# A change to a kernel

A Trainium2 kernel in Tile for eight cores. Each change is traced through the code before it is run; then its result is given, and at the end why.

## The inputs

From the reference program:

~~~python
D_MODEL = 1024
BATCH = 1
SEQ = 256
DEPTH = 1
D_MIX = D_MODEL
ATTN_WIDTH = D_MIX // 2
CONV_WIDTH = D_MIX - ATTN_WIDTH
N_HEADS = 8
HEAD_DIM = ATTN_WIDTH // N_HEADS
CONV_KERNEL = 31
MOBA_BLOCK = 256
MOBA_TOPK = 3
Q_CHUNK = 64
ROPE_THETA = 10000.0
D_FF = -(-8 * D_MODEL // (3 * 256)) * 256
EPS = 1e-6
D_IN = 3 * ATTN_WIDTH + 2 * CONV_WIDTH
kernel_name = "hymba_conformer_moba_swiglu"
_drawn_inputs = setup_float32
def setup_float32(seed: int = 0) -> dict:
    key = jax.random.key(0)
    ks = jax.random.split(key, 16)
    f32 = jnp.float32
    L = DEPTH
    def nrm(k, shape, scale):
        return jax.random.normal(k, shape, f32) * scale
    return {
        "x": jax.random.normal(ks[0], (BATCH, SEQ, D_MODEL), f32),
        "norm1_g": 1.0 + nrm(ks[1], (L, D_MODEL), 0.02),
        "w_in": nrm(ks[2], (L, D_MODEL, D_IN), D_MODEL ** -0.5),
        "glu_b": nrm(ks[3], (L, 2 * CONV_WIDTH), 0.02),
        "q_norm_g": 1.0 + nrm(ks[4], (L, HEAD_DIM), 0.02),
        "k_norm_g": 1.0 + nrm(ks[5], (L, HEAD_DIM), 0.02),
        "dw_w": nrm(ks[6], (L, CONV_KERNEL, CONV_WIDTH), CONV_KERNEL ** -0.5),
        "dw_b": nrm(ks[7], (L, CONV_WIDTH), 0.02),
        "conv_ln_g": 1.0 + nrm(ks[8], (L, CONV_WIDTH), 0.02),
        "conv_ln_b": nrm(ks[9], (L, CONV_WIDTH), 0.02),
        "w_out": nrm(ks[10], (L, D_MIX, D_MODEL), D_MIX ** -0.5),
        "norm2_g": 1.0 + nrm(ks[11], (L, D_MODEL), 0.02),
        "w_gate": nrm(ks[12], (L, D_MODEL, D_FF), D_MODEL ** -0.5),
        "w_up": nrm(ks[13], (L, D_MODEL, D_FF), D_MODEL ** -0.5),
        "w_down": nrm(ks[14], (L, D_FF, D_MODEL), D_FF ** -0.5),
    }
def setup_float32(seed=0):
    import zlib
    import numpy as np
    out = dict(_drawn_inputs(seed))
    spreads = {}
    factors = {'norm1_g': 4.977,
     'glu_b': 6.43,
     'q_norm_g': 8.0,
     'k_norm_g': 8.0,
     'dw_b': 9.299,
     'conv_ln_g': 19.186,
     'conv_ln_b': 19.161,
     'norm2_g': 4.096}
    for name, (base, spread) in spreads.items():
        noise = np.random.default_rng([zlib.crc32(name.encode()), seed]).standard_normal(out[name].shape)
        drawn = base * np.exp(spread * noise) if base else spread * noise
        out[name] = __import__('jax').numpy.asarray(drawn.astype(out[name].dtype))
    for name, factor in factors.items():
        out[name] = (out[name] * factor).astype(out[name].dtype)
    return out
def setup_inputs():
    return {k: jnp.asarray(v).astype(jnp.bfloat16) for k, v in setup_float32(0).items()}
~~~

## The kernel

This version passes the check below.

~~~python
import numpy as np
from concourse import mybir
import concourse.bass as bass
F32 = mybir.dt.float32
BF = mybir.dt.bfloat16
ALU = mybir.AluOpType
ACTF = mybir.ActivationFunctionType
AX = mybir.AxisListType
G = [list(range(8))]
ALLAX = ("core_a", "core_b", "hbm")
def input_shard_spec():
    return {
        "w_out": (None, None, ALLAX),
        "w_gate": (None, None, ALLAX),
        "w_up": (None, None, ALLAX),
        "w_down": (None, None, ALLAX),
        "dw_w": (None, None, ALLAX),
        "dw_b": (None, ALLAX),
        "conv_ln_g": (None, ALLAX),
        "conv_ln_b": (None, ALLAX),
        "norm2_g": (None, ALLAX),
    }
def _consts():
    pos = np.arange(256, dtype=np.float32)
    inv = (10000.0 ** (-np.arange(0, 64, 2, dtype=np.float32) / 64)).astype(np.float32)
    ang = pos[:, None] * inv[None, :]
    cos, sin = np.cos(ang), np.sin(ang)
    tab = np.stack([cos, -sin, sin], 1).reshape(2, 128, 3, 32).transpose(1, 0, 2, 3)
    return tab.reshape(128, 192)
def kernel(tc, ins, outs):
    nc = tc.nc
    cs_d = nc.inline_tensor(_consts(), name="c_cs")
    x = ins["x"][0]
    out = outs[0][0]
    w_in = ins["w_in"][0]
    sync = mybir.DependencyInfo(mybir.DependencyClass.Sync, mybir.DependencyReason.DATA)
    def after(later, earlier):
        tc.add_manual_dep(later.ins, earlier.ins.name, sync, reason="load placement")
    with tc.sbuf_pool(name="sb", bufs=1) as sb, tc.psum_pool(name="ps", bufs=1) as ps, \
            nc.allow_non_contiguous_dma(reason="column slices"):
        T = lambda shape, dt, name: sb.tile(shape, dt, name=name)
        def P(shape, dt, name, tag):
            return ps.tile(shape, dt, name=name, tag=tag, bufs=4 if tag == "mm" else 2)
        stg = T([128, 8, 4], F32, "stg")
        SP = ((0, 64), (64, 64), (128, 128))
        mix = [T([128, 8, n], BF, f"mix{q}") for q, (_, n) in enumerate(SP)]
        h2 = [T([128, 8, 128], BF, f"h2_{t}") for t in range(2)]
        s2g = [T([128, 8, 1], F32, f"s2g{t}") for t in range(2)]
        ag = [[T([128, w, 128], BF, f"ag{t}{f}") for f, w in enumerate((8, 8, 6))] for t in range(2)]
        y = [T([128, 8, 128], BF, f"y{t}") for t in range(2)]
        shared = [stg] + s2g + mix + h2 + ag[0] + ag[1] + y
        xh = [T([128, 2, 512], BF, f"xh{c}") for c in range(2)]
        g1n = T([8, 128], BF, "g1n")
        win = [T([128, 8, 64], BF, f"win{b}") for b in range(5)]
        cs = T([128, 192], F32, "cs")
        gqk = T([128, 2, 64], BF, "gqk")
        dwn = T([31, 64], BF, "dwn")
        glun = T([2, 64], BF, "glun")
        dwbn = T([1, 64], BF, "dwbn")
        lnn = T([2, 64], BF, "lnn")
        g2n = T([1, 128], BF, "g2n")
        x_own = T([128, 2, 128], BF, "x_own")
        wout = T([128, 8, 128], BF, "wout")
        wg = T([128, 8, 352], BF, "wg")
        wu = T([128, 8, 352], BF, "wu")
        wd = T([128, 22, 128], BF, "wd")
        xr = x.rearrange("(t p) f -> p t f", p=128)
        wv = w_in.rearrange("(k p) (b f) -> p k b f", p=128, f=512)
        with tc.manual_schedule(), \
                tc.collective(replica_groups=G, shared_outs=[t[:] for t in shared], sems=14) as cc:
            sem_st, *sem_q, sem_y0, sem_ya, sem_y1 = cc.sems
            sem_m, sem_h, sem_s, sem_f = sem_q[0:3], sem_q[3:5], sem_q[5:3:-1], sem_q[6:10]
            def loads(items):
                done, todo, group = {}, [], []
                for k, (eng, tile, o, i) in enumerate(items):
                    if not isinstance(eng, tuple):
                        if group:
                            done[(s, 16 * len(group))] = group
                        s, group = tc.alloc_semaphore(f"ld_{tile.name}"), []
                    group.append(tile[:])
                    todo.append((eng[0] if isinstance(eng, tuple) else eng, o, i, s))
                done[(s, 16 * len(group))] = group
                with tc.tile_critical(done=done):
                    for eng, o, i, s in todo:
                        eng.dma_start(out=o, in_=i).then_inc(s, 16)
            def gather(dst, src, sem, pattern="R p f -> S p R f", **sizes):
                inc = cc.remote_dma_broadcast_einops(dst, src, remote_sem=sem, repeat=pattern, strict_dest=False,
                                                      sizes=sizes or None)
                cc.wait_inc(sem, inc, acquire=[dst])
            dum = T([128, 512], BF, "dum")
            nc.vector.memset(dum[:], 0.0)
            junk = T([1, 4], F32, "junk")
            nc.scalar.preload_act_table(ACTF.Exp)
            nc.scalar.dma_start(out=g1n[:], in_=ins["norm1_g"][0].rearrange("(k f) -> k f", f=128))
            for c in range(2):
                nc.sync.dma_start(out=xh[c][:], in_=xr[:, :, c * 512:(c + 1) * 512])
            nc.sync.dma_start(out=dwn[:], in_=ins["dw_w"][0])
            apid = nc.scalar.partition_id()
            for b in (4, 3):
                nc.scalar.dma_start(out=win[b][:], in_=wv[:, :, b, bass.ds(apid * 64, 64)])
            spid = nc.sync.partition_id()
            glu2 = ins["glu_b"][0].rearrange("(u f) -> u f", u=2)[:, bass.ds(spid * 64, 64)]
            wl = [(nc.sync, win[b], win[b][:], wv[:, :, b, bass.ds(spid * 64, 64)]) for b in range(3)]
            nc.sync.dma_start(out=glun[:], in_=glu2)
            nc.sync.dma_start(out=win[0][:], in_=wv[:, :, 0, bass.ds(spid * 64, 64)])
            loads(wl[1:2] + [((nc.sync,), dwbn, dwbn[:], ins["dw_b"][:, :])] + wl[2:3])
            nc.sync.dma_start(out=g2n[:], in_=ins["norm2_g"][:, :])
            for i, n in enumerate(("conv_ln_g", "conv_ln_b")):
                nc.sync.dma_start(out=lnn[i:i + 1, :], in_=ins[n][:, :])
            onesf = T([128, 128], F32, "ones")
            nc.gpsimd.memset(onesf[:], 1.0)
            ident = T([128, 128], BF, "ident")
            nc.gpsimd.affine_select(out=ident[:], in_=onesf[:], pattern=[[-1, 128]], compare_op=ALU.is_equal,
                                    fill=0.0, base=0, channel_multiplier=1)
            nc.gpsimd.dma_start(out=cs[:], in_=cs_d[:, :])
            for i, n in enumerate(("q_norm_g", "k_norm_g")):
                nc.gpsimd.dma_start(out=gqk[:, i, :], in_=ins[n][0].partition_broadcast(128))
            mask = T([128, 256], BF, "mask")
            nc.vector.memset(mask[:], 0.0)
            nc.gpsimd.affine_select(out=mask[:, 128:256], in_=mask[:, 0:128], pattern=[[-1, 128]],
                                    compare_op=ALU.is_ge, fill=-1e30, base=0, channel_multiplier=1)
            hsh = T([128, 288], BF, "hsh")
            nc.vector.memset(hsh[:, 0:30], 0.0)
            nc.vector.memset(hsh[:, 285:288], 0.0)
            mhalf = T([128, 4], F32, "mhalf")
            nc.vector.memset(mhalf[:], -0.5)
            onecb = T([128, 1], BF, "onecb")
            nc.vector.memset(onecb[:], 1.0)
            onesr = T([1, 128], BF, "onesr")
            nc.vector.memset(onesr[:], 1.0)
            identf = T([128, 128], F32, "identf")
            nc.vector.tensor_copy(identf[:], ident[:])
            ident2 = T([128, 64], BF, "ident2")
            for h in range(2):
                hs = slice(64 * h, 64 * h + 64)
                nc.vector.tensor_copy(ident2[hs, :], ident[hs, hs])
            part512 = T([128, 64], F32, "part512")
            nc.vector.memset(part512[:], 1.0 / 512)
            eps8 = T([128, 8], F32, "eps8")
            nc.vector.memset(eps8[:], 1e-6 / 8)
            warm = [0]
            def dummies(n, wp=None, tag="sm"):
                if wp is None:
                    warm[0] += 1
                    wp = P([128, 512], F32, f"warm{warm[0]}", tag)[:]
                for _ in range(n):
                    nc.tensor.matmul(wp, lhsT=dum[:, 0:128], rhs=dum[:], start=True, stop=True)
            nc.sync.dma_start(out=x_own[:], in_=xr[:, :, bass.ds(spid * 128, 128)])
            wov = ins["w_out"][0].rearrange("(s r p) f -> s p r f", s=2, p=64)
            for s in range(2):
                nc.sync.dma_start(out=wout[64 * s:64 * s + 64], in_=wov[s])
            wgv = ins["w_gate"][0].rearrange("(k p) f -> p k f", p=128)
            wuv = ins["w_up"][0].rearrange("(k p) f -> p k f", p=128)
            nc.sync.dma_start(out=wg[:, 0:4], in_=wgv[:, 0:4])
            w0 = P([128, 512], F32, "w0", "mm")[:]
            dummies(5, w0)
            ssx = T([128, 2, 2], F32, "ssx")
            sqj = T([128, 2, 512], BF, "sqj")
            sqk = T([128, 2, 512], BF, "sqk")
            def squares(c):
                nc.scalar.activation(out=sqj[:, c], in_=xh[c][:, 0, :], func=ACTF.Square, scale=1.0 / 32,
                                     accum_out=ssx[:, 0, c:c + 1])
                nc.vector.scalar_tensor_tensor(out=sqk[:, c], in0=xh[c][:, 1, :], scalar=1.0 / 1024, in1=xh[c][:, 1, :],
                                               op0=ALU.mult, op1=ALU.mult, accum_out=ssx[:, 1, c:c + 1])
            g1p = P([128, 8], BF, "g1p", "sm")
            nc.tensor.transpose(g1p[:], g1n[:], ident[0:8, 0:8])
            sc1 = T([128, 8], F32, "sc1")
            xgT = T([128, 8, 256], BF, "xgT")
            xts = {}
            def xT(k):
                xts[k] = P([128, 2, 128], BF, f"xt{k}", {2: "sm", 3: "mm", 4: "mm", 5: "mm", 7: "sm"}.get(k, "xt"))[:]
                for t in range(2):
                    nc.tensor.transpose(xts[k][:, t, :], xh[k // 4][:, t, (k % 4) * 128:(k % 4) * 128 + 128], ident[:])
            def xev(k, eng):
                src = xts[k].rearrange("p t f -> p (t f)")
                if eng == "v":
                    nc.vector.tensor_scalar(out=xgT[:, k, :], in0=src, scalar1=sc1[:, k:k + 1], scalar2=None,
                                            op0=ALU.mult)
                else:
                    nc.scalar.activation(out=xgT[:, k, :], in_=src, func=ACTF.Copy, scale=sc1[:, k:k + 1])
            v1t = P([128, 16], F32, "v1t", "sm")
            v1p = v1t[:]
            squares(0)
            nc.vector.tensor_copy(sc1[:], g1p[:])
            xT(0)
            dummies(1, w0)
            xT(1)
            xT(2)
            xev(0, "v")
            squares(1)
            xT(3)
            xev(1, "v")
            msx = T([128, 2], F32, "msx")
            nc.vector.scalar_tensor_tensor(out=msx[:], in0=ssx[:, :, 0], scalar=1e-6, in1=ssx[:, :, 1], op0=ALU.add,
                                           op1=ALU.add)
            rsx = T([128, 2], F32, "rsx")
            nc.gpsimd.tensor_tensor(out=rsx[:], in0=msx[:], in1=mhalf[:, 0:2], op=ALU.pow)
            xT(4)
            xT(5)
            for h in range(2):
                hs = slice(64 * h, 64 * h + 64)
                nc.tensor.matmul(v1t[hs, :], lhsT=dwn[:], rhs=ident[0:31, h:h + 31:2], start=True, stop=True)
            sc2 = T([128, 16], F32, "sc2")
            xev(2, "s")
            xev(3, "s")
            nc.vector.tensor_copy(sc2[:], v1p)
            dg = T([128, 16, 64], BF, "dg")
            nc.gpsimd.tensor_tensor(out=dg[:], in0=ident2[:].unsqueeze(1).to_broadcast([128, 16, 64]),
                                    in1=sc2[:].unsqueeze(2).to_broadcast([128, 16, 64]), op=ALU.mult)
            xT(6)
            xT(7)
            xev(4, "v")
            xev(5, "s")
            xev(6, "v")
            xev(7, "s")
            rbp = P([128, 128], F32, "rbp", "sm")
            rbc = T([128, 128], F32, "rbc")
            ga = {u: P([128, 128], F32, f"ga{u}", "mm")[:] for u in (4, 3)}
            for u in (4, 3):
                for k in range(8):
                    for t in range(2):
                        nc.tensor.matmul(ga[u][64 * t:64 * t + 64, :], lhsT=win[u][:, k, :],
                                         rhs=xgT[:, k, t * 128:(t + 1) * 128], start=(k == 0), stop=(k == 7))
                if u == 4:
                    for t in range(2):
                        nc.tensor.matmul(rbp[64 * t:64 * t + 64, :], lhsT=rsx[:, t:t + 1].to_broadcast([128, 64]),
                                         rhs=identf[:], start=True, stop=True)
                    v1q = P([128, 2], F32, "v1q", "sm")
                    for h in range(2):
                        nc.tensor.matmul(v1q[64 * h:64 * h + 64, :], lhsT=glun[:], rhs=ident[0:2, 0:2], start=True,
                                         stop=True)
            nc.vector.tensor_copy(rbc[:], rbp[:])
            glc = T([128, 2], F32, "glc")
            nc.scalar.mul(glc[:], v1q[:], 0.5)
            hgg, hglua = glc[:, 1:2], glc[:, 0:1]
            gsv = T([128, 128], F32, "gsv")
            nc.vector.tensor_tensor(out=gsv[:], in0=ga[4], in1=rbc[:], op=ALU.mult)
            th = T([128, 128], F32, "th")
            nc.scalar.activation(out=th[:], in_=gsv[:], func=ACTF.Tanh, scale=0.5, bias=hgg)
            asv = T([128, 128], F32, "asv")
            nc.vector.tensor_tensor(out=asv[:], in0=ga[3], in1=rbc[:], op=ALU.mult)
            as2 = T([128, 128], F32, "as2")
            nc.vector.tensor_scalar(out=as2[:], in0=asv[:], scalar1=0.5, scalar2=hglua, op0=ALU.mult, op1=ALU.add)
            for t, o in ((0, 30), (1, 157)):
                hs = slice(64 * t, 64 * t + 64)
                nc.vector.scalar_tensor_tensor(out=hsh[hs, o:o + 128], in0=th[hs], scalar=1.0, in1=as2[hs],
                                               op0=ALU.add, op1=ALU.mult)
            nc.vector.tensor_copy(hsh[64:128, 29:157], hsh[0:64, 30:158])
            nc.vector.tensor_copy(hsh[0:64, 158:286], hsh[64:128, 157:285])
            At = T([128, 2, 4, 32], F32, "At")
            Bt = T([128, 2, 2, 2, 32], F32, "Bt")
            tabs = cs[:, 0:192].rearrange("p (t c d) -> p t c d", t=2, c=3)
            g4 = gqk.rearrange("p i (s d) -> p (i s) d", s=2)
            nc.gpsimd.tensor_tensor(out=At[:], in0=tabs[:, :, 0, :].unsqueeze(2).to_broadcast([128, 2, 4, 32]),
                                    in1=g4.unsqueeze(1).to_broadcast([128, 2, 4, 32]), op=ALU.mult)
            for s in range(2):
                nc.gpsimd.tensor_tensor(out=Bt[:, :, :, s, :],
                                        in0=tabs[:, :, 1 + s, :].unsqueeze(2).to_broadcast([128, 2, 2, 32]),
                                        in1=gqk[:, :, 32 - 32 * s:64 - 32 * s].unsqueeze(1).to_broadcast([128, 2, 2, 32]),
                                        op=ALU.mult)
            qk = P([128, 2, 2, 64], F32, "qk", "mm")[:]
            for i in range(2):
                for t in range(2):
                    for k in range(8):
                        nc.tensor.matmul(qk[:, t, i, :], lhsT=xgT[:, k, t * 128:(t + 1) * 128], rhs=win[i][:, k, :],
                                         start=(k == 0), stop=(k == 7))
            v2p = P([128, 4], F32, "v2p", "sm")
            nc.tensor.matmul(v2p[64:128, 0:2], lhsT=lnn[:], rhs=ident[0:2, 0:2], start=True, stop=True)
            nc.tensor.matmul(v2p[:, 3:4], lhsT=g2n[:], rhs=ident[0:1, 0:1], start=True, stop=True)
            cv = [P([128, 64], F32, f"cv{t}", "xt")[:] for t in range(2)]
            for t in range(2):
                nc.tensor.matmul(cv[t], lhsT=onesr[:], rhs=dwbn[:], start=True, stop=False)
                for j in range(16):
                    nc.tensor.matmul(cv[t], lhsT=hsh[:, 2 * j + 128 * t:2 * j + 128 * t + 128], rhs=dg[:, j, :],
                                     start=False, stop=(j == 15))
            sq2 = T([128, 4, 64], F32, "sq2")
            nc.scalar.activation(out=sq2[:], in_=qk.rearrange("p t i d -> p (t i) d"), func=ACTF.Square)
            ssq = T([128, 2, 2], F32, "ssq")
            nc.vector.tensor_reduce(out=ssq[:].rearrange("p i t -> p t i"),
                                    in_=sq2[:].rearrange("p (t i) d -> p t i d", t=2), axis=AX.X, op=ALU.add)
            m1 = T([128, 2, 2, 64], F32, "m1")
            nc.vector.tensor_tensor(out=m1[:].rearrange("p t i d -> p t (i d)"),
                                    in0=qk.rearrange("p t i d -> p t (i d)"),
                                    in1=At[:].rearrange("p t a d -> p t (a d)"), op=ALU.mult)
            y4 = T([128, 2, 2], F32, "y4")
            nc.vector.scalar_tensor_tensor(out=y4[:], in0=msx[:].unsqueeze(1).to_broadcast([128, 2, 2]), scalar=64e-6,
                                           in1=ssq[:], op0=ALU.mult, op1=ALU.add)
            m2 = T([128, 2, 2, 2, 32], F32, "m2")
            qkh = qk.rearrange("p t i (s d) -> p t i s d", s=2)
            for s_ in range(2):
                nc.vector.tensor_tensor(out=m2[:, :, :, s_, :], in0=qkh[:, :, :, 1 - s_, :], in1=Bt[:, :, :, s_, :],
                                        op=ALU.mult)
            r4 = T([128, 2, 2], F32, "r4")
            nc.gpsimd.tensor_tensor(out=r4[:, 1, :], in0=y4[:, 1, :], in1=mhalf[:, 0:2], op=ALU.pow)
            rk = T([128, 2, 64], F32, "rk")
            qkb = T([128, 2, 2, 64], BF, "qkb")
            m2f = m2[:].rearrange("p t i s d -> p t i (s d)")
            nc.gpsimd.tensor_tensor(out=rk[:], in0=m1[:, :, 1, :], in1=m2f[:, :, 1, :], op=ALU.add)
            nc.gpsimd.tensor_tensor(out=r4[:, 0, :], in0=y4[:, 0, :], in1=mhalf[:, 2:4], op=ALU.pow)
            hln = T([128, 2], F32, "hln")
            nc.scalar.mul(hln[64:128, :], v2p[64:128, 0:2], 0.5)
            g2 = T([128, 1], F32, "g2")
            nc.scalar.copy(g2[:], v2p[:, 3:4])
            s4 = T([128, 2, 2], F32, "s4")
            csq = T([128, 2, 64], F32, "csq")
            cvs = T([128, 2, 64], F32, "cvs")
            for t in range(2):
                nc.vector.scalar_tensor_tensor(out=cvs[:, t, :], in0=cv[t], scalar=1.0, in1=part512[:], op0=ALU.mult,
                                               op1=ALU.mult, accum_out=s4[:, 0, t:t + 1])
                if t == 0:
                    nc.vector.tensor_tensor(out=qkb[:, :, 0, :], in0=m1[:, :, 0, :], in1=m2f[:, :, 0, :], op=ALU.add)
                sti = nc.vector.scalar_tensor_tensor(out=csq[:, t, :], in0=cvs[:, t, :], scalar=512.0, in1=cvs[:, t, :],
                                               op0=ALU.mult, op1=ALU.mult, accum_out=s4[:, 1, t:t + 1])
            v_ps = P([128, 2, 64], F32, "v_ps", "mm")
            for t in range(2):
                for k in range(8):
                    nc.tensor.matmul(v_ps[:, t, :], lhsT=xgT[:, k, t * 128:(t + 1) * 128], rhs=win[2][:, k, :],
                                     start=(k == 0), stop=(k == 7))
            gather(stg[:], s4[:].rearrange("p a t -> p (a t)"), sem_st)
            ld = nc.sync.dma_start(out=wg[:, 4:8], in_=wgv[:, 4:8])
            after(ld, sti)
            nc.sync.dma_start(out=wu[:, 0:4], in_=wuv[:, 0:4])
            nc.sync.dma_start(out=wu[:, 4:8], in_=wuv[:, 4:8])
            wdv = ins["w_down"][0].rearrange("(p j) f -> p j f", j=22)
            for t in range(2):
                nc.vector.tensor_scalar(out=qkb[:, t, 1, :], in0=rk[:, t, :], scalar1=r4[:, 1, t:t + 1], scalar2=8.0,
                                        op0=ALU.mult, op1=ALU.mult)
            v_sb = T([128, 2, 64], BF, "v_sb")
            def v_scale(t):
                nc.scalar.activation(out=v_sb[:, t, :], in_=v_ps[:, t, :], func=ACTF.Copy, scale=rsx[:, t:t + 1])
            qkT = [T([64, 256], BF, f"qkT{i}") for i in range(2)]
            s_ps = [P([128, 256], F32, f"s{t}", "mm") for t in range(2)]
            for i in range(2):
                tq = P([64, 256], BF, f"tq{i}", "sm")
                for t in range(2):
                    nc.tensor.transpose(tq[:, t * 128:(t + 1) * 128], qkb[:, t, i, :], ident[:])
                nc.scalar.copy(qkT[i][:], tq[:])
                if i == 0:
                    v_scale(0)
            v_scale(1)
            for t in range(2):
                n = 128 * (t + 1)
                nc.tensor.matmul(s_ps[t][:, 0:n], lhsT=ident[:], rhs=mask[:, 256 - n:256], start=True, stop=False)
            for t in range(2):
                n = 128 * (t + 1)
                nc.tensor.matmul(s_ps[t][:, 0:n], lhsT=qkT[0][:, t * 128:(t + 1) * 128], rhs=qkT[1][:, 0:n],
                                 start=False, stop=True)
            dummies(4, tag="mm")
            nm = T([128, 2], F32, "nm")
            bs = T([128, 2], F32, "bs")
            smx = T([128, 2], F32, "smx")
            rc = T([128, 2], F32, "rc")
            pe = T([128, 3, 128], BF, "pe")
            pev = lambda tl, t: tl[:, t:2 * t + 1, :].rearrange("p b f -> p (b f)")
            def rowmax(t):
                nc.vector.tensor_reduce(out=nm[:, t:t + 1], in_=s_ps[t][:, 0:128 * (t + 1)], axis=AX.X, op=ALU.max,
                                        negate=True)
            def expo(t):
                nc.vector.tensor_tensor(out=bs[:, t:t + 1], in0=nm[:, t:t + 1], in1=r4[:, 0, t:t + 1], op=ALU.mult)
                nc.scalar.activation(out=pev(pe, t), in_=s_ps[t][:, 0:128 * (t + 1)], func=ACTF.Exp,
                                     scale=r4[:, 0, t:t + 1], bias=bs[:, t:t + 1], accum_out=smx[:, t:t + 1])
            mus = T([128, 4], F32, "mus")
            nv = T([128, 2], F32, "nv")
            ve = T([128, 2], F32, "ve")
            rl = T([128, 2], F32, "rl")
            nc.vector.tensor_reduce(out=mus[:], in_=stg[:].rearrange("p r a -> p a r"), axis=AX.X, op=ALU.add)
            nc.vector.tensor_tensor(out=nv[:], in0=mus[:, 0:2], in1=mus[:, 0:2], op=ALU.mult)
            nc.vector.scalar_tensor_tensor(out=ve[:], in0=mus[:, 2:4], scalar=1e-6, in1=nv[:], op0=ALU.add,
                                           op1=ALU.subtract)
            nc.gpsimd.tensor_tensor(out=rl[:], in0=ve[:], in1=mhalf[:, 0:2], op=ALU.pow)
            for t in range(2):
                rowmax(t)
                expo(t)
            z = T([128, 2, 64], BF, "z")
            zA, zB = ([P([128, 128], F32, f"z{n}{t}", ("sm", "xt")[t]) for t in range(2)] for n in "AB")
            drc = T([128, 2, 128], BF, "drc")
            pt = T([128, 3, 128], BF, "pt")
            tz = T([128, 2, 128], F32, "tz")
            yh = T([128, 2, 128], F32, "yh")
            co = T([128, 2, 128], BF, "co")
            at_sb = T([64, 2, 128], BF, "at_sb")
            H = slice(64, 128)
            def zT(t):
                for zz in (zA, zB):
                    nc.tensor.matmul(zz[t][64:128, :], lhsT=z[:, t, :], rhs=ident[:], start=True, stop=True)
            def tanh(t):
                nc.scalar.activation(out=tz[H, t, :], in_=zA[t][H, :], func=ACTF.Tanh, scale=hln[H, 0:1],
                                     bias=hln[H, 1:2])
            def affine(t):
                nc.vector.tensor_scalar(out=yh[H, t, :], in0=zB[t][H, :], scalar1=hln[H, 0:1], scalar2=hln[H, 1:2],
                                        op0=ALU.mult, op1=ALU.add)
            def conv_out(t):
                return nc.vector.scalar_tensor_tensor(out=co[H, t, :], in0=tz[H, t, :], scalar=1.0, in1=yh[H, t, :],
                                                      op0=ALU.add, op1=ALU.mult)
            def recip(t):
                nc.vector.reciprocal(rc[:, t:t + 1], smx[:, t:t + 1])
            def recip_diag(t):
                nc.vector.tensor_scalar(out=drc[:, t, :], in0=ident[:], scalar1=rc[:, t:t + 1], scalar2=None,
                                        op0=ALU.mult)
            def probs(t):
                ptp = P([128, t + 1, 128], F32, f"ptp{t}", "mm")
                for b in range(t + 1):
                    nc.tensor.matmul(ptp[:, b, :], lhsT=pe[:, t + b, :], rhs=drc[:, t, :], start=True, stop=True)
                return ptp
            def norm(t):
                nc.vector.tensor_scalar(out=z[:, t, :], in0=cv[t], scalar1=mus[:, t:t + 1],
                                        scalar2=rl[:, t:t + 1], op0=ALU.subtract, op1=ALU.mult)
            norm(0)
            zT(0)
            recip(0)
            recip_diag(0)
            ptp0 = probs(0)
            tanh(0)
            norm(1)
            recip(1)
            zT(1)
            affine(0)
            nc.scalar.copy(pt[:, 0:1, :], ptp0[:])
            nc.scalar.mul(drc[:, 1, :], ident[:], rc[:, 1:2])
            conv_out(0)
            at0 = P([64, 128], F32, "attn0", "mm")[:]
            nc.tensor.matmul(at0, lhsT=v_sb[:, 0, :], rhs=pt[:, 0, :], start=True, stop=True)
            tanh(1)
            ptp1 = probs(1)
            dummies(1, tag="mm")
            nc.vector.tensor_copy(at_sb[:, 0, :], at0)
            nc.scalar.copy(pt[:, 1:3, :], ptp1[:])
            affine(1)
            conv_out(1)
            at1 = P([64, 128], F32, "attn1", "mm")[:]
            nc.tensor.matmul(at1, lhsT=v_sb[:, 0, :], rhs=pt[:, 1, :], start=True, stop=False)
            nc.tensor.matmul(at1, lhsT=v_sb[:, 1, :], rhs=pt[:, 2, :], start=False, stop=True)
            nc.vector.tensor_copy(at_sb[:, 1, :], at1)
            def pos(tile, q):
                p0, n = SP[q]
                return tile[:, p0 // 128, p0 % 128:p0 % 128 + n]
            def mix_send(q, conv):
                src = pos(co[H] if conv else at_sb, q)
                inc = cc.remote_dma_broadcast_einops(mix[q][H if conv else slice(0, 64)], src, remote_sem=sem_m[q],
                                                     repeat="R p f -> S p R f", strict_dest=False)
                if not conv:
                    cc.wait_inc(sem_m[q], 2 * inc, acquire=[mix[q][:]])
            mix_send(0, True)
            mix_send(1, True)
            mix_send(0, False)
            mix_send(1, False)
            mix_send(2, True)
            mix_send(2, False)
            nc.scalar.activation(out=junk[:, 1:2], in_=tz[64:65, 1, 0:1], func=ACTF.Silu)
            x2g = T([128, 2, 128], BF, "x2g")
            x2s = T([128, 2, 128], BF, "x2s")
            x2b = T([128, 2, 128], BF, "x2b")
            xo = [P([128, n], F32, f"xo{q}", "mm")[:] for q, (_, n) in enumerate(SP)]
            s2 = T([128, 2], F32, "s2")
            def part(q):
                p0, n = SP[q]
                return slice(p0 % 128, p0 % 128 + n), p0 // 128
            def norm2(t):
                sp2 = P([128, 1], F32, f"sp2{t}", "sm")
                nc.tensor.matmul(sp2[:], lhsT=x2s[:, t, :], rhs=onecb[:], start=True, stop=True)
                op = nc.scalar.copy(s2[:, t:t + 1], sp2[:])
                inc = cc.remote_dma_broadcast_einops(s2g[t][:], s2[:, t:t + 1], remote_sem=sem_s[t],
                                                     repeat="R p f -> S p R f", strict_dest=False)
                cc.wait_inc(sem_s[t], (1 + t) * inc, acquire=[s2g[t][:]] + [h2[1][:]] * t)
                return op
            x2n = T([128, 2, 128], F32, "x2n")
            def project(q):
                nc.tensor.matmul(xo[q], lhsT=x_own[:, part(q)[1], :], rhs=ident[:, part(q)[0]], start=True, stop=False)
                for r in range(8):
                    nc.tensor.matmul(xo[q], lhsT=wout[:, r, :], rhs=mix[q][:, r, :], start=False, stop=(r == 7))
                nc.vector.tensor_scalar(out=pos(x2g, q), in0=xo[q], scalar1=g2[:], scalar2=None, op0=ALU.mult)
                half = part(q)[1]
                sem = sem_h[half]
                inc = cc.remote_dma_broadcast_einops(h2[half][:, :, part(q)[0]], pos(x2g, q), remote_sem=sem,
                                                     repeat="R p f -> S p R f", strict_dest=False)
                if q == 1:
                    cc.wait_inc(sem, 2 * inc, acquire=[h2[half][:]])
                nc.scalar.activation(out=pos(x2s, q), in_=xo[q], func=ACTF.Square)
            project(0)
            project(1)
            dummies(2)
            s2i = norm2(0)
            ld = nc.sync.dma_start(out=wd[:, 0:8], in_=wdv[:, 0:8])
            after(ld, s2i)
            for q in range(2):
                nc.scalar.copy(pos(x2b, q), xo[q])
            project(2)
            nc.scalar.copy(pos(x2b, 2), xo[2])
            def residual(t):
                xn = P([128, 128], F32, f"xn{t}", "mm" if t else "sm")
                nc.tensor.matmul(xn[:], lhsT=x2b[:, t, :], rhs=ident[:], start=True, stop=True)
                nc.scalar.copy(x2n[:, t, :], xn[:])
            FF = ((0, 8), (8, 8), (16, 6))
            gup, agi = {}, {}
            sil = T([128, 2, 352], F32, "sil")
            act = T([128, 2, 352], BF, "act")
            actT = T([128, 2, 3, 128], BF, "actT")
            wq = [w.rearrange("p k (q j) -> p k q j", j=22) for w in (wg, wu)]
            r2 = T([128, 2], F32, "r2")
            def gu(t, c, a, mid=None):
                j0, w = FF[c]
                gup[t, c, a] = P([128, 512], F32, f"gu{t}{c}{a}", "mm" if c else "xt")[:, 0:16 * w].rearrange(
                    "p (q j) -> p q j", j=w)
                for r in range(8):
                    nc.tensor.matmul(gup[t, c, a], lhsT=h2[t][:, r, :], rhs=wq[a][:, r, :, j0:j0 + w],
                                     start=(r == 0), stop=(r == 7))
                    if r == 5 and mid:
                        mid()
            def piece(t, f):
                j0, w = FF[f]
                fs = slice(16 * j0, 16 * (j0 + w))
                o, a = (v[:, t, fs].rearrange("p (q j) -> p q j", j=w) for v in (sil, act))
                nc.scalar.activation(out=o, in_=gup[t, f, 0], func=ACTF.Silu, scale=r2[:, t:t + 1])
                nc.vector.scalar_tensor_tensor(out=a, in0=gup[t, f, 1], scalar=r2[:, t:t + 1],
                                               in1=o, op0=ALU.mult, op1=ALU.mult)
            def turn(t, f):
                j0, w = FF[f]
                m = 16 * w
                tp = P([128, 128], BF, f"tp{t}{f}", "sm")
                nc.tensor.transpose(tp[0:m, :], act[:, t, 16 * j0:16 * (j0 + w)], ident[:])
                nc.vector.tensor_copy(actT[0:m, t, f, :], tp[0:m, :])
                sem = sem_f[0] if t == 0 else sem_f[1 + f]
                agi[sem] = agi.get(sem, 0) + cc.remote_dma_broadcast_einops(
                    ag[t][f][:], actT[0:m, t, f, :], remote_sem=sem, repeat="R (q j) f -> S (R q) j f",
                    sizes=dict(q=16, j=w), strict_dest=False)
                if (t, f) == (0, 2):
                    cc.wait_inc(sem, agi[sem], acquire=[a[:] for a in ag[0]])
                elif t == 1:
                    cc.wait_inc(sem, agi[sem], acquire=[ag[t][f][:]])
            def down(t, f, mid=None):
                if f == 0:
                    dn[t] = P([128, 128], F32, f"dn{t}", "xt")[:]
                j0, w = FF[f]
                for j in range(w):
                    if j == 3 and mid:
                        mid()
                    nc.tensor.matmul(dn[t], lhsT=ag[t][f][:, j, :], rhs=wd[:, j0 + j, :], start=(j0 + j == 0),
                                     stop=(j0 + j == 21))
            dn = {}
            ob = T([128, 2, 128], BF, "ob")
            ms2 = T([128, 2], F32, "ms2")
            ms8 = T([128, 2, 8], F32, "ms8")
            def row_scale(t):
                nc.vector.scalar_tensor_tensor(out=ms8[:, t, :], in0=s2g[t][:].rearrange("p r o -> p (r o)"),
                                               scalar=1.0 / 1024, in1=eps8[:], op0=ALU.mult, op1=ALU.add,
                                               accum_out=ms2[:, t:t + 1])
                nc.gpsimd.tensor_tensor(out=r2[:, t:t + 1], in0=ms2[:, t:t + 1], in1=mhalf[:, 0:1], op=ALU.pow)
            def late():
                s2i = norm2(1)
                for j0, j1 in ((8, 16), (16, 22)):
                    ld = nc.sync.dma_start(out=wd[:, j0:j1], in_=wdv[:, j0:j1])
                    after(ld, s2i)
            residual(0)
            row_scale(0)
            gu(0, 0, 0)
            gu(0, 0, 1, late)
            piece(0, 0)
            row_scale(1)
            gu(0, 1, 0)
            gu(0, 1, 1)
            piece(0, 1)
            gu(0, 2, 0, lambda: turn(0, 0))
            gu(0, 2, 1)
            turn(0, 1)
            piece(0, 2)
            gu(1, 0, 0)
            gu(1, 0, 1, lambda: turn(0, 2))
            piece(1, 0)
            gu(1, 1, 0)
            gu(1, 1, 1, lambda: turn(1, 0))
            piece(1, 1)
            gu(1, 2, 0)
            gu(1, 2, 1)
            turn(1, 1)
            piece(1, 2)
            down(0, 0)
            down(0, 1, lambda: turn(1, 2))
            residual(1)
            down(0, 2)
            nc.vector.tensor_tensor(out=ob[:, 0, :], in0=dn[0], in1=x2n[:, 0, :], op=ALU.add)
            gather(y[0][:], ob[:, 0, :], sem_y0)
            nc.sync.dma_start(out=out[0:128, :], in_=y[0][:].rearrange("p r f -> p (r f)"))
            for f in range(3):
                down(1, f)
            nc.vector.tensor_tensor(out=ob[:, 1, :], in0=dn[1], in1=x2n[:, 1, :], op=ALU.add)
            for u, sem in enumerate((sem_ya, sem_y1)):
                us = slice(64 * u, 64 * u + 64)
                gather(y[1][us], ob[us, 1, :], sem)
            for u in range(2):
                us = slice(64 * u, 64 * u + 64)
                (nc.sync if u else nc.gpsimd).dma_start(out=out[128 + 64 * u:192 + 64 * u, :], in_=y[1][us].rearrange("p r f -> p (r f)"))
~~~

## The check

Each version is built for the chip and then run in the instruction-level simulator with its race detector on. The run must end, and the outputs must be finite and agree with the reference within bounds. A version can fail by a data race, a semaphore race, a deadlock, NaN or inf, wrong values, a read of memory that it has not written, or a refusal by the build. The simulator fills memory that was never written with NaN and refuses most reads of bytes that still belong to an earlier tile. Tile gives a tile its slot at its first write; tiles of one tag take their slots in the order in which the code first writes them, while other ready work may be reordered; a deadlock over slots is found when the kernel is built.

## Change 1, to the kernel above

~~~diff
--- before.py
+++ after.py
@@ -41,7 +41,7 @@
         T = lambda shape, dt, name: sb.tile(shape, dt, name=name)
         def P(shape, dt, name, tag):
             return ps.tile(shape, dt, name=name, tag=tag, bufs=4 if tag == "mm" else 2)
-        stg = T([128, 8, 4], F32, "stg")
+        stg = T([128, 9, 4], F32, "stg")
         SP = ((0, 64), (64, 64), (128, 128))
         mix = [T([128, 8, n], BF, f"mix{q}") for q, (_, n) in enumerate(SP)]
         h2 = [T([128, 8, 128], BF, f"h2_{t}") for t in range(2)]
@@ -122,6 +122,8 @@
             hsh = T([128, 288], BF, "hsh")
             nc.vector.memset(hsh[:, 0:30], 0.0)
             nc.vector.memset(hsh[:, 285:288], 0.0)
+            nc.vector.memset(stg[:, 8, 0:2], 0.0)
+            nc.vector.memset(stg[:, 8, 2:4], 1e-6)
             mhalf = T([128, 4], F32, "mhalf")
             nc.vector.memset(mhalf[:], -0.5)
             onecb = T([128, 1], BF, "onecb")
@@ -278,13 +280,13 @@
             ssq = T([128, 2, 2], F32, "ssq")
             nc.vector.tensor_reduce(out=ssq[:].rearrange("p i t -> p t i"),
                                     in_=sq2[:].rearrange("p (t i) d -> p t i d", t=2), axis=AX.X, op=ALU.add)
+            y4 = T([128, 2, 2], F32, "y4")
+            nc.vector.scalar_tensor_tensor(out=y4[:], in0=msx[:].unsqueeze(1).to_broadcast([128, 2, 2]), scalar=64e-6,
+                                           in1=ssq[:], op0=ALU.mult, op1=ALU.add)
             m1 = T([128, 2, 2, 64], F32, "m1")
             nc.vector.tensor_tensor(out=m1[:].rearrange("p t i d -> p t (i d)"),
                                     in0=qk.rearrange("p t i d -> p t (i d)"),
                                     in1=At[:].rearrange("p t a d -> p t (a d)"), op=ALU.mult)
-            y4 = T([128, 2, 2], F32, "y4")
-            nc.vector.scalar_tensor_tensor(out=y4[:], in0=msx[:].unsqueeze(1).to_broadcast([128, 2, 2]), scalar=64e-6,
-                                           in1=ssq[:], op0=ALU.mult, op1=ALU.add)
             m2 = T([128, 2, 2, 2, 32], F32, "m2")
             qkh = qk.rearrange("p t i (s d) -> p t i s d", s=2)
             for s_ in range(2):
@@ -309,14 +311,14 @@
                                                op1=ALU.mult, accum_out=s4[:, 0, t:t + 1])
                 if t == 0:
                     nc.vector.tensor_tensor(out=qkb[:, :, 0, :], in0=m1[:, :, 0, :], in1=m2f[:, :, 0, :], op=ALU.add)
-                sti = nc.vector.scalar_tensor_tensor(out=csq[:, t, :], in0=cvs[:, t, :], scalar=512.0, in1=cvs[:, t, :],
-                                               op0=ALU.mult, op1=ALU.mult, accum_out=s4[:, 1, t:t + 1])
+                sti = nc.scalar.activation(out=csq[:, t, :], in_=cv[t], func=ACTF.Square, scale=512.0 ** -0.5,
+                                           accum_out=s4[:, 1, t:t + 1])
             v_ps = P([128, 2, 64], F32, "v_ps", "mm")
             for t in range(2):
                 for k in range(8):
                     nc.tensor.matmul(v_ps[:, t, :], lhsT=xgT[:, k, t * 128:(t + 1) * 128], rhs=win[2][:, k, :],
                                      start=(k == 0), stop=(k == 7))
-            gather(stg[:], s4[:].rearrange("p a t -> p (a t)"), sem_st)
+            gather(stg[:, 0:8], s4[:].rearrange("p a t -> p (a t)"), sem_st)
             ld = nc.sync.dma_start(out=wg[:, 4:8], in_=wgv[:, 4:8])
             after(ld, sti)
             nc.sync.dma_start(out=wu[:, 0:4], in_=wuv[:, 0:4])
@@ -345,7 +347,7 @@
                 n = 128 * (t + 1)
                 nc.tensor.matmul(s_ps[t][:, 0:n], lhsT=qkT[0][:, t * 128:(t + 1) * 128], rhs=qkT[1][:, 0:n],
                                  start=False, stop=True)
-            dummies(4, tag="mm")
+            dummies(3, tag="mm")
             nm = T([128, 2], F32, "nm")
             bs = T([128, 2], F32, "bs")
             smx = T([128, 2], F32, "smx")
@@ -355,22 +357,21 @@
             def rowmax(t):
                 nc.vector.tensor_reduce(out=nm[:, t:t + 1], in_=s_ps[t][:, 0:128 * (t + 1)], axis=AX.X, op=ALU.max,
                                         negate=True)
+            def bias(t):
+                (nc.gpsimd if t else nc.vector).tensor_tensor(out=bs[:, t:t + 1], in0=nm[:, t:t + 1],
+                                                              in1=r4[:, 0, t:t + 1], op=ALU.mult)
             def expo(t):
-                nc.vector.tensor_tensor(out=bs[:, t:t + 1], in0=nm[:, t:t + 1], in1=r4[:, 0, t:t + 1], op=ALU.mult)
                 nc.scalar.activation(out=pev(pe, t), in_=s_ps[t][:, 0:128 * (t + 1)], func=ACTF.Exp,
                                      scale=r4[:, 0, t:t + 1], bias=bs[:, t:t + 1], accum_out=smx[:, t:t + 1])
             mus = T([128, 4], F32, "mus")
-            nv = T([128, 2], F32, "nv")
             ve = T([128, 2], F32, "ve")
             rl = T([128, 2], F32, "rl")
             nc.vector.tensor_reduce(out=mus[:], in_=stg[:].rearrange("p r a -> p a r"), axis=AX.X, op=ALU.add)
-            nc.vector.tensor_tensor(out=nv[:], in0=mus[:, 0:2], in1=mus[:, 0:2], op=ALU.mult)
-            nc.vector.scalar_tensor_tensor(out=ve[:], in0=mus[:, 2:4], scalar=1e-6, in1=nv[:], op0=ALU.add,
-                                           op1=ALU.subtract)
-            nc.gpsimd.tensor_tensor(out=rl[:], in0=ve[:], in1=mhalf[:, 0:2], op=ALU.pow)
-            for t in range(2):
-                rowmax(t)
-                expo(t)
+            for t in range(2):
+                nc.vector.scalar_tensor_tensor(out=ve[:, t:t + 1], in0=mus[:, t:t + 1], scalar=mus[:, t:t + 1],
+                                               in1=mus[:, 2 + t:3 + t], op0=ALU.mult, op1=ALU.subtract, reverse1=True)
+            for t in range(2):
+                nc.gpsimd.tensor_tensor(out=rl[:, t:t + 1], in0=ve[:, t:t + 1], in1=mhalf[:, 0:1], op=ALU.pow)
             z = T([128, 2, 64], BF, "z")
             zA, zB = ([P([128, 128], F32, f"z{n}{t}", ("sm", "xt")[t]) for t in range(2)] for n in "AB")
             drc = T([128, 2, 128], BF, "drc")
@@ -405,21 +406,28 @@
             def norm(t):
                 nc.vector.tensor_scalar(out=z[:, t, :], in0=cv[t], scalar1=mus[:, t:t + 1],
                                         scalar2=rl[:, t:t + 1], op0=ALU.subtract, op1=ALU.mult)
+            rowmax(0)
+            bias(0)
+            expo(0)
+            rowmax(1)
+            bias(1)
+            expo(1)
             norm(0)
             zT(0)
             recip(0)
             recip_diag(0)
             ptp0 = probs(0)
+            dummies(1, tag="mm")
             tanh(0)
+            affine(0)
+            recip(1)
             norm(1)
-            recip(1)
-            zT(1)
-            affine(0)
             nc.scalar.copy(pt[:, 0:1, :], ptp0[:])
             nc.scalar.mul(drc[:, 1, :], ident[:], rc[:, 1:2])
             conv_out(0)
             at0 = P([64, 128], F32, "attn0", "mm")[:]
             nc.tensor.matmul(at0, lhsT=v_sb[:, 0, :], rhs=pt[:, 0, :], start=True, stop=True)
+            zT(1)
             tanh(1)
             ptp1 = probs(1)
             dummies(1, tag="mm")
@@ -427,7 +435,13 @@
             nc.scalar.copy(pt[:, 1:3, :], ptp1[:])
             affine(1)
             conv_out(1)
-            at1 = P([64, 128], F32, "attn1", "mm")[:]
+            def part(q):
+                p0, n = SP[q]
+                return slice(p0 % 128, p0 % 128 + n), p0 // 128
+            xo = [P([128, n], F32, f"xo{q}", "mm")[:] for q, (_, n) in enumerate(SP)]
+            for q in range(3):
+                nc.tensor.matmul(xo[q], lhsT=x_own[:, part(q)[1], :], rhs=ident[:, part(q)[0]], start=True, stop=False)
+            at1 = P([64, 128], F32, "attn1", "sm")[:]
             nc.tensor.matmul(at1, lhsT=v_sb[:, 0, :], rhs=pt[:, 1, :], start=True, stop=False)
             nc.tensor.matmul(at1, lhsT=v_sb[:, 1, :], rhs=pt[:, 2, :], start=False, stop=True)
             nc.vector.tensor_copy(at_sb[:, 1, :], at1)
@@ -441,8 +455,8 @@
                 if not conv:
                     cc.wait_inc(sem_m[q], 2 * inc, acquire=[mix[q][:]])
             mix_send(0, True)
+            mix_send(0, False)
             mix_send(1, True)
-            mix_send(0, False)
             mix_send(1, False)
             mix_send(2, True)
             mix_send(2, False)
@@ -450,11 +464,7 @@
             x2g = T([128, 2, 128], BF, "x2g")
             x2s = T([128, 2, 128], BF, "x2s")
             x2b = T([128, 2, 128], BF, "x2b")
-            xo = [P([128, n], F32, f"xo{q}", "mm")[:] for q, (_, n) in enumerate(SP)]
             s2 = T([128, 2], F32, "s2")
-            def part(q):
-                p0, n = SP[q]
-                return slice(p0 % 128, p0 % 128 + n), p0 // 128
             def norm2(t):
                 sp2 = P([128, 1], F32, f"sp2{t}", "sm")
                 nc.tensor.matmul(sp2[:], lhsT=x2s[:, t, :], rhs=onecb[:], start=True, stop=True)
@@ -465,7 +475,6 @@
                 return op
             x2n = T([128, 2, 128], F32, "x2n")
             def project(q):
-                nc.tensor.matmul(xo[q], lhsT=x_own[:, part(q)[1], :], rhs=ident[:, part(q)[0]], start=True, stop=False)
                 for r in range(8):
                     nc.tensor.matmul(xo[q], lhsT=wout[:, r, :], rhs=mix[q][:, r, :], start=False, stop=(r == 7))
                 nc.vector.tensor_scalar(out=pos(x2g, q), in0=xo[q], scalar1=g2[:], scalar2=None, op0=ALU.mult)
~~~

### Trace

1. Hunks in order.
   - `stg` grows from [128, 8, 4] to [128, 9, 4] F32, which is 144 bytes per partition.
   - Two VectorE memsets fill row 8 of `stg`.
   - `y4` moves ahead of `m1`.
   - The square sum `s4[:, 1, t]` moves from VectorE to a ScalarE Square that reads `cv[t]` in PSUM (tag "xt").
   - The gather destination becomes `stg[:, 0:8]`.
   - The dummies before the softmax go from 4 to 3.
   - `bias(t)` is split out of `expo`, with t=1 on GpSimd. `nv` goes, `ve` becomes two fused instructions and `rl` two pows.
   - The attention and conv phase is reordered, with one more "mm" dummy tile.
   - `part` and `xo` move up, the three opening matmuls of `xo` leave `project`, and `attn1` goes from "mm" to "sm".
   - `mix_send(0, False)` goes ahead of `mix_send(1, True)`.

2. Are all bytes of `stg` written before `mus` reads `stg[:]`? Rows 0 to 7 come from the gather, where `cc.wait_inc(sem, inc, acquire=[dst])` now acquires `stg[:, 0:8]`. Row 8 gets columns 0:2 = 0.0 and 2:4 = 1e-6. Together they cover 9 x 4 words. `stg[:].rearrange("p r a -> p a r")` reduces over nine entries, and `mus` stays [128, 4].

3. Can another core's write collide with the memset? `stg` is in `shared`, and peers may write early. They write bytes 0 to 127 of each partition, the memsets bytes 128 to 143. The bytes are disjoint, and the address is the same on every core because the program is the same. The printed lines do not show whether the builder objects to a local write into a listed shared tile before its acquire. Nothing in the arithmetic of bytes is wrong. The slice keeps sizes p=128, R=8, f=4 for "S p R f". A sliced destination is already a pattern of the code in `h2[half][:, :, part(q)[0]]`.

4. Are the statistics equal? Old: `cvs` = cv/512, then 512 * cvs * cvs = cv²/512. New: (cv * 512^-0.5)² = cv²/512, summed by `accum_out`. The mean half still comes from `cvs` with `part512`. With row 8, `mus[:, 2:4]` is E[c²] + 1e-6 and `mus[:, 0:2]` is unchanged. The new `ve` takes in0 = mus_t, multiplies by scalar mus_t, then with `reverse1=True` the subtract is in1 - product: E[c²] + 1e-6 - mean². Without the reversal the sign would be negative and the pow would give NaN; the keyword names the second operation, so the sign is right. The old expression had the same value.

5. Is the ScalarE Square legal and ordered? ScalarE may read PSUM, and the output `csq` is in SBUF. `cv[t]` is also read by VectorE for `cvs`, and two readers of one bank can collide. The language's bank tracker serializes same-bank accesses of two engines within a tensor, so the pair is ordered. ScalarE and VectorE write different words of `s4`, and the gather reads all four, so it depends on both. `sti` is now the ScalarE instruction of t=1, and `after(ld, sti)` only uses `.ins`. ScalarE needs `hln` and `g2` before it, which come from `v2p`, issued on TensorE before `cv`; no wait points backward.

6. Does `y4` read something unwritten after its move? It needs `msx` (early) and `ssq`, whose reduction is the line above. `r4` reads it later.

7. Can GpSimd do `bias(1)`? Inputs `nm[:, 1:2]` and `r4[:, 0, 1:2]` and output `bs[:, 1:2]` are all SBUF. `rowmax(1)` on VectorE stands before it and `expo(1)` after it. GpSimd has the two `rl` pows ahead, which wait for `ve`, which waits for the statistics gather. That gather was sent before any of these instructions on every core, so no core waits on a later act of another. The pows take `mhalf[:, 0:1]`, a [128, 1] operand matching `ve[:, t:t + 1]`.

8. Queue orders in the reordered block.
   - VectorE: rowmax(0), bias(0), rowmax(1), norm(0), recip(0), recip_diag(0), affine(0), recip(1), norm(1), conv_out(0), `at_sb` copy 0, affine(1), conv_out(1), `at_sb` copy 1.
   - ScalarE: expo(0), expo(1), tanh(0), `pt` copy 0, `drc` 1, tanh(1), `pt` copy 1:3.
   - TensorE: zT(0), probs(0), dummy, at0, zT(1), probs(1), dummy, three `xo` openings, at1.

   affine(0) needs zT(0), which needs norm(0): both are earlier. recip(1) needs `smx` from expo(1), whose bias comes from rowmax(1). `at0` needs `pt` copy 0, which needs ptp0. probs(1) needs `drc` 1, from recip(1). No engine waits on its own later instruction.

9. "xt" slots (2): `cv0` and `cv1`, then `zA1` and `zB1`. The latter are first written by zT(1), after norm(0) and norm(1), the last readers of `cv0` and `cv1`. The Squares finished before `s4` was sent. The two `z` tiles therefore get slots.

10. "mm" slots (4), first writes in order: s0, s1, warm, ptp0, warm, attn0, ptp1, warm, xo0, xo1, xo2. s0 and s1 end with expo(0) and expo(1), ptp0 with the `pt` copy, attn0 with the VectorE copy, ptp1 with the ScalarE copy; dummies end with their matmul. By xo2 at most one of attn0 and ptp1 need have ended, and both releases depend only on TensorE work before the openings. affine(1) and conv_out(1) need zT(1), also before. The next "mm" tiles after xo2 are the `gu(0, 1, a)` tiles, well after `project` and the `x2b` copies of `xo0` and `xo1`.

11. Does `attn1` in "sm" find a slot? zA0 and zB0 hold both "sm" slots; tanh(0) and affine(0) free them before at1. The next "sm" tiles, `dummies(2)` and `sp20`, come after the `at_sb` copy. `attn1` is [64, 128] F32, 512 bytes, within a bank.

12. Are the opened accumulations damaged? `xo[q]` starts with `start=True, stop=False`, and `project` continues with `start=False`. The Trainium skill's PSUM page says a first matmul clears bits over its whole bank and quadrants. Two live tiles never share a bank here, because each slot is a bank: 4 + 2 + 2 = 8. at1, the dummies and sp2 land in other banks while `xo` lives. Input `x_own` is loaded early, and `ident` is built early. `part` is defined before its new use, and `project` still closes over it.

13. Sends: each `sem_m[q]` still receives a conv and an attention broadcast, and its wait is `2 * inc` after both. Swapping two sends with different semaphores leaves the counts alone. Every core issues the same order, and the wait for q=0 needs only q=0 sends, which precede it everywhere. `co` and `at_sb` are complete before the sends.

14. Weighing. Values, slots, queue orders and semaphore counts all close. The riskiest new access is the local memset of row 8 in the shared `stg`; `gather(stg[:, 0:8], ...)` keeps remote bytes apart from it. The remaining doubt is a builder rule on shared tiles that is not printed, and the `reverse1` keyword. The forecast is a pass.

Verdict before the run: it passes the check (chance of passing: 83 in 100).

### Result

The version passed the check.

## Why change 1 passed

A near version deadlocked:

~~~text
concourse.bass_interp.DeadlockException: Deadlock detected!
Tile warm4_582 (needed by I-583, InstMatmult from kernel.py::149) is waiting for a slot of tag 'sm' of pool 'ps' (bufs=2); all of that tag's slots are held by xo0_534, xo1_535.
If the tiles on a line above must be live at the same time, raise bufs= for their tag or give some of them another tag.
Core 0, ins I-584, InstMatmult from kernel.py::149 deadlocked waiting for instruction I-583, InstMatmult from kernel.py::149 to start in instruction I-584
Core 0, ins I-586, InstMatmult from kernel.py::470 deadlocked waiting for instruction I-584, InstMatmult from kernel.py::149 to start in instruction I-586
[cut]
~~~

From that version to this one:

~~~diff
--- before.py
+++ after.py
@@ -439,8 +439,8 @@
                 p0, n = SP[q]
                 return slice(p0 % 128, p0 % 128 + n), p0 // 128
-            xo = [P([128, n], F32, f"xo{q}", ("sm", "sm", "mm")[q])[:] for q, (_, n) in enumerate(SP)]
+            xo = [P([128, n], F32, f"xo{q}", "mm")[:] for q, (_, n) in enumerate(SP)]
             for q in range(3):
                 nc.tensor.matmul(xo[q], lhsT=x_own[:, part(q)[1], :], rhs=ident[:, part(q)[0]], start=True, stop=False)
-            at1 = P([64, 128], F32, "attn1", "mm")[:]
+            at1 = P([64, 128], F32, "attn1", "sm")[:]
             nc.tensor.matmul(at1, lhsT=v_sb[:, 0, :], rhs=pt[:, 1, :], start=True, stop=False)
             nc.tensor.matmul(at1, lhsT=v_sb[:, 1, :], rhs=pt[:, 2, :], start=False, stop=True)
~~~

The easiest place to break was the slots held by `xo`. The change opens all three sums before `at1`. `xo[0]` and `xo[1]` stay live until `nc.scalar.copy(pos(x2b, q), xo[q])`, which the code places after `dummies(2)` and `norm2(0)`. Both of those need the tag "sm": `warm4` by the default of `dummies`, then `sp20`, which names it. Slot counts come from `bufs=4 if tag == "mm" else 2`.

The near version gave `xo[0]` and `xo[1]` the tag "sm". Its message says `warm4_582` waits for "sm", with both slots held by `xo0_534` and `xo1_535`. Matmul I-586 (by its line, 470, that of `norm2`) waits behind I-584 and I-583. ScalarE copies `s2` from `sp2` before it copies `x2b`, so nothing could free the slots.

The line that prevents this is `xo = [P([128, n], F32, f"xo{q}", "mm")[:] ...`. The same diff moves `attn1` to "sm", but the message does not name it. `attn1` takes a slot that `zA0` and `zB0` give up, and its copy into `at_sb` ends it before the sends. "mm" has four slots, so the three `xo` tiles leave one over, and its next tiles are those of `gu(0, 1, a)`, after the `x2b` copies. The slot rule is Tile's; the message shows it.

On a chip. No chip run of this version is shown, and a pass in the simulator leaves that open.

The trace in hindsight. The forecast was right. Steps 10 and 11 decided it: `xo` in "mm" with `gu(0, 1, a)` as the next users, and "sm" left for `attn1`, `dummies(2)` and `sp20`. Step 10 places the `x2b` copies before `gu`, but the trace does not spell out that they stand behind `norm2(0)` on ScalarE, which is the order that would have closed a cycle in "sm". Steps 3 and 14 left open a builder rule about local writes to a shared tile, and the `reverse1` keyword; the result settles both for this check, and nothing beyond the simulator.

To carry over. When PSUM accumulations are opened earlier, follow each tile to its last reader and check that every tile of the same tag first written in between, dummies included, still finds a slot without that reader.
